# A change to a kernel

A Trainium2 kernel in raw Bass. Each change is traced through the code before it is run; then its result is given, and at the end why.

## The inputs

From the reference program:

~~~python
D_MODEL = 2048
BATCH = 1
SEQ = 256
DEPTH = 1
CHUNK = 64
Q_BLOCK = 128
FOX_HEADS = 8
FOX_HEAD_DIM = 128
FOX_WIDTH = FOX_HEADS * FOX_HEAD_DIM
HG_HEADS = 8
HG_KEY_DIM = 128
HG_VAL_DIM = 128
HG_KW = HG_HEADS * HG_KEY_DIM
HG_VW = HG_HEADS * HG_VAL_DIM
PEER_HEADS = 8
PEER_NKEYS = 128
PEER_EXPERTS = PEER_NKEYS * PEER_NKEYS
PEER_DKEY = 256
PEER_HALF = PEER_DKEY // 2
PEER_TOPK = 16
PEER_TOK_BLOCK = 128
EPS = 1e-6
SPLIT_SIZES = (FOX_WIDTH, FOX_WIDTH, FOX_WIDTH, FOX_HEADS,
               HG_KW, HG_KW, HG_VW, HG_VW,
               D_MODEL, D_MODEL)
N_IN = sum(SPLIT_SIZES)
kernel_name = "fox_hgrn2_peer_gated_hybrid"
_drawn_inputs = setup_inputs
def setup_inputs(seed: int = 0) -> dict:
    key = jax.random.key(seed)
    ks = jax.random.split(key, 16)
    f32 = jnp.float32
    nrm = lambda k, shape, s: (jax.random.normal(k, shape, f32) * s)
    return {
        "x": nrm(ks[0], (BATCH, SEQ, D_MODEL), 1.0),
        "norm1_g": 1.0 + nrm(ks[1], (DEPTH, D_MODEL), 0.02),
        "w_in": nrm(ks[2], (DEPTH, D_MODEL, N_IN), D_MODEL ** -0.5),
        "fox_f_bias": 2.0 + nrm(ks[3], (DEPTH, FOX_HEADS), 0.1),
        "hg_lb_logits": nrm(ks[4], (DEPTH + 1, HG_KW), 0.1),
        "hg_norm_g": 1.0 + nrm(ks[5], (DEPTH, HG_VW), 0.02),
        "w_a_up": nrm(ks[6], (DEPTH, FOX_WIDTH, D_MODEL), FOX_WIDTH ** -0.5),
        "w_b_up": nrm(ks[7], (DEPTH, HG_VW, D_MODEL), HG_VW ** -0.5),
        "w_o": nrm(ks[8], (DEPTH, D_MODEL, D_MODEL), D_MODEL ** -0.5),
        "norm2_g": 1.0 + nrm(ks[9], (DEPTH, D_MODEL), 0.02),
        "peer_wq": nrm(ks[10], (DEPTH, D_MODEL, PEER_HEADS * PEER_DKEY), D_MODEL ** -0.5),
        "peer_keys": nrm(ks[11], (DEPTH, PEER_HEADS, 2, PEER_NKEYS, PEER_HALF), PEER_HALF ** -0.5),
        "peer_u": nrm(ks[12], (DEPTH, PEER_EXPERTS, D_MODEL), D_MODEL ** -0.5),
        "peer_v": nrm(ks[13], (DEPTH, PEER_EXPERTS, D_MODEL), (PEER_HEADS * PEER_TOPK) ** -0.5),
        "norm_f_g": 1.0 + nrm(ks[14], (D_MODEL,), 0.02),
    }
def setup_inputs(seed=0):
    import zlib
    import numpy as np
    out = dict(_drawn_inputs(seed))
    spreads = {}
    factors = {'norm1_g': 4.518,
     'fox_f_bias': 3.882,
     'hg_lb_logits': 8.0,
     'hg_norm_g': 21.357,
     'norm2_g': 64.0,
     'norm_f_g': 7.763}
    for name, (base, spread) in spreads.items():
        noise = np.random.default_rng([zlib.crc32(name.encode()), seed]).standard_normal(out[name].shape)
        drawn = base * np.exp(spread * noise) if base else spread * noise
        out[name] = __import__('jax').numpy.asarray(drawn.astype(out[name].dtype))
    for name, factor in factors.items():
        out[name] = (out[name] * factor).astype(out[name].dtype)
    return out
~~~

## The kernel

This version passes the check below. Parts that the changes do not touch are left out, as marked.

~~~python
import numpy as np
import concourse.bass as bass
from concourse import mybir
from contextlib import ExitStack
P = 128
S = 256
NT = S // P
D = 2048
KD = D // P
H = 8
HW = H * P
GW = 512
# ... lines 13 to 15 left out
TOPK = 16
NSEL = H * TOPK
# ... lines 18 to 25 left out
def units_of(g):
    narrow = G_AUP <= g < G_GB or (G_GB <= g < G_WO and (g - G_GB) % 2)
    return (HW if narrow else D) // P // UK
UNIT0 = [sum(units_of(i) for i in range(g)) for g in range(G_END + 1)]
LEVELS = 8
MASKED = LEVELS - 1
SLOTS = 8
# ... lines 33 to 40 stand in the diff
VHALF = (slice(0, 768), slice(768, DW))
# ... lines 42 to 55 stand in the diff
    uses = [("vectors", 0)] + [(f"h{n}", n % 2) for n in range(4)]
    for lv in range(MASKED):
# ... lines 58 to 60 left out
    for pair in range(4):
# ... lines 62 to 70 left out
def use_number(name):
    half, count = half_of(name), 0
    for other, h in USES:
        count += h == half
# ... lines 75 to 98 stand in the diff
class Chain:
    def __init__(self, engine, sem):
        self.engine, self.sem, self.n, self.turn = engine, sem, 0, 0
    def link(self, instruction):
        self.n += 1
        instruction.then_inc(self.sem, 1)
        self.engine.wait_ge(self.sem, self.n + self.turn)
# ... lines 106 to 110 left out
def build(nc, x, norm1_g, w_in, fox_f_bias, hg_lb_logits, hg_norm_g, w_a_up, w_b_up, w_o, norm2_g,
          peer_wq, peer_keys, peer_u, v_gather, v_dense, norm_f_g, out):
    fp32, u32, f32r = mybir.dt.float32, mybir.dt.uint32, mybir.dt.float32r
    ALU, ACT, AX = mybir.AluOpType, mybir.ActivationFunctionType, mybir.AxisListType
# ... lines 115 to 125 left out
    with ctx:
        def sb(name, shape, dt=fp32):
            return ctx.enter_context(nc.sbuf_tensor(name, shape, dt))
        def sem(name):
            return ctx.enter_context(nc.semaphore(name))
        ident = sb("ident", [P, P])
# ... lines 132 to 134 left out
        wff = sb("wff", [P, KD, H])
# ... lines 136 to 142 left out
        gsum = sb("gsum", [P, 2, H])
# ... lines 144 to 146 left out
        def at(name, kib, shape, dt=fp32):
            return nc.alloc_sbuf_tensor_at(name, [P, *shape], dt, offset=arena_at + int(kib * 1024))
        X = at("X", 0, [NT, D])
# ... lines 150 to 154 left out
        slots = [at(f"slots{j}", kib, [D]) for j, kib in enumerate(ROW_AT)]
# ... lines 156 to 158 left out
        N1 = at("N1", 112, [NT, D])
# ... lines 160 to 162 left out
        h2T_lo = at("h2T_lo", 128, [KD, S], f32r)
        ya_hi = at("ya_hi", 128, [H, S], f32r)
        ya_lo = at("ya_lo", 136, [H, S], f32r)
        V1 = at("V1", 144, [NT * HW])
        T1 = at("T1", 152, [16 * S])
# ... lines 168 to 181 stand in the diff
            lo, room[0] = room[0], room[0] + int(np.prod(shape)) * 4
            assert room[0] <= 16 * 1024
            return nc.alloc_sbuf_tensor_at(name, [P, *shape], dt, offset=arena_at + 96 * 1024 + lo)
        hid_sum = fox_mask[:, :].rearrange("p (t k) -> p t k", t=NT)
# ... lines 186 to 192 stand in the diff
            assert spot[0] <= 12 * 1024
# ... lines 194 to 200 stand in the diff
        o_hg = Z1[:, 0:8 * S].rearrange("p (t f) -> p t f", t=NT)
        hg_v, hg_gate = N1[:, :, 0:HW], N1[:, :, HW:D]
        fqT = Z2[:, 0:8 * S].rearrange("p (h s) -> p h s", h=H)
        fkT = Z2[:, 8 * S:16 * S].rearrange("p (h s) -> p h s", h=H)
        pqT = T2[:, D:2 * D].rearrange("p (a u s) -> p a u s", a=2, s=S)
# ... lines 206 to 223 left out
        iota_p = ff_room[:, S:S + P]
        acc = ctx.enter_context(nc.psum_tensor("acc", [P, 2, 2 * GW], fp32))
        scr = ctx.enter_context(nc.psum_tensor("scr", [P, 2, 2 * GW], fp32))
        vbank = scr[:, 1, 0:GW]
        iota_ps, iota16_ps = vbank[:, 0:P], vbank[:, P:P + TOPK]
# ... lines 229 to 234 stand in the diff
        hi_ready, lo_ready = sem("hi_ready"), sem("lo_ready")
# ... lines 236 to 259 left out
        h_used = sem("h_used")
        shifted, gate_exp, expert_ready = sem("shifted"), sem("gate_exp"), sem("expert_ready")
        granted, granted_w = sem("granted"), sem("granted_w")
# ... lines 263 to 268 stand in the diff
            sem("a_one"), sem("a_dist"), [sem("a_ready0"), sem("a_ready1_pool"), sem("a_ready1_dve"), sem("a_ready1_act")], sem("b_hot_ready"), sem("hot_used"), sem("scattered"))
        start_landed = [sem(f"start_landed{j}") for j in range(CRING)]
# ... lines 271 to 277 left out
        def _(sp):
            sp.dma_start(vec[:, :], hg_lb_logits.rearrange("l (h p) -> (l h) p", p=P)).then_inc(vec_in, 16)
            for t in (1, 0):
                sp.dma_start(X[:, t, :], x_d[:, t, :]).then_inc(x_in[t], 16)
            sp.dma_start(gain1, norm1_g.partition_broadcast(P).rearrange("q l f -> q (l f)")).then_inc(gain1_in, 16)
            def load(src, cols, m, u, wait=True):
# ... lines 284 to 294 left out
            sp.dma_start(wff[:, :, :], w_in_d[:, :, COL_FF:COL_FF + H]).then_inc(small_in, 16)
            sp.dma_start(ff_bias[:, :], fox_f_bias.rearrange("l h -> h l")).then_inc(small_in, 16)
# ... lines 297 to 302 left out
            with sp.Fori(0, 4) as i:
                for m in range(units_of(G_GB)):
                    load(w_in_d, ds(COL_GB + i * GW, GW), m, UNIT0[G_GB] + m + 6 * i)
                for m in range(units_of(G_GB + 1)):
                    load(w_b_d, ds(i * GW, GW), m, UNIT0[G_GB + 1] + m + 6 * i)
            load_loop(G_WO, 4, w_o_d, 0)
# ... lines 309 to 317 stand in the diff
            for n in range(RAWS, BLOCKS):
                sp.wait_ge(v_ready, 2 * (n - RAWS) + 2)
                sp.sem_inc(granted_w, 1)
                load_v(n)
            for n in range(2 * NT):
                t, cols = n // 2, slice(n % 2 * D // 2, (n % 2 + 1) * D // 2)
                sp.wait_ge(y_ready, n + 1)
                sp.dma_start(out_d[:, t, cols], X[:, t, cols]).then_inc(out_done, 16)
            sp.wait_ge(out_done, 16 * 2 * NT)
        @block.gpsimd
        def _(pool):
# ... lines 329 to 358 left out
            for lv in range(LEVELS):
# ... lines 360 to 362 left out
                e_lo, e_up = halves(level[lv % 2], size)
# ... lines 364 to 376 left out
            pool.wait_ge(merged_split, 4)
# ... lines 378 to 385 stand in the diff
                    pool.wait_ge(group_done, G_END)
                if uses_before(q, j):
# ... lines 388 to 421 stand in the diff
                pool.sem_inc(granted, 1)
                pool.indirect_dma_start(starts[s % CRING][:, :], None, v_gather[:, :],
                                        bass.IndirectOffsetOnAxis(ap=expert[:, s // NSEL, s % NSEL:s % NSEL + 1], axis=0)
                                        ).then_inc(start_landed[s % CRING], 16)
        @block.scalar
        def _(act):
            a = nc.scalar
            def hi(g, m, i=0, per=0):
# ... lines 430 to 433 left out
                a.activation(w_hi[:, m % 2, :, :], raw[:, m % 2, :, :], ACT.Copy).then_inc(hi_ready, 1)
# ... lines 435 to 584 left out
            for t in range(NT):
                a.activation(N1[:, t, :], N1[:, t, :], ACT.Copy, scale=stat[:, 3, t:t + 1]).then_inc(h2_ready, 1)
            hi(G_WQ + 1, 2)
            hi(G_WQ + 1, 3)
# ... lines 589 to 634 stand in the diff
                last.then_inc(a_dist, 1)
# ... lines 636 to 681 stand in the diff
                act.wait_ge(v_landed[n % RAWS], 16 * (n // RAWS + 1))
                if n >= 2:
                    act.wait_ge(v_used, 2 * (n - 2) + 2)
# ... lines 685 to 691 stand in the diff
                act.wait_ge(squared, 1 + 4 * NT + n + 1)
# ... lines 693 to 695 left out
        def _(dve):
# ... lines 697 to 699 left out
            for free in (*acc_free, gb_used):
                dve.sem_inc(free, 1)
            for free in (hot_used, scattered):
                dve.sem_inc(free, 2)
# ... lines 704 to 757 left out
            def copy_group(g, to):
                dve.wait_ge(group_done, g + 1)
                src = acc[:, g % 2, :]
                if len(to.shape) == 3:
                    src = src.rearrange("p (t n) -> p t n", t=NT)
# ... lines 763 to 828 left out
            def place(lv):
# ... lines 830 to 837 left out
                for side in range(2):
                    half = scratch(f"{stem}{'ab'[side]}")
                    to = attn[:, side * H:(side + 1) * H, :]
# ... lines 841 to 1084 left out
            def select_part(t, pair, part):
                us, hs = slice(4 * pair, 4 * pair + 4), slice(2 * pair, 2 * pair + 2)
                ks = slice(2 * pair * TOPK, 2 * (pair + 1) * TOPK)
# ... lines 1088 to 1126 left out
                if part == 7:
# ... lines 1128 to 1130 left out
                    v.tensor_copy(expert[:, t, ks], flat).then_inc(expert_ready, 1)
# ... lines 1132 to 1134 left out
            def copy_q(n):
                copy_group(G_WQ + n, T2[:, D + n % 2 * 2 * GW:D + (n % 2 + 1) * 2 * GW])
                copied(G_WQ + n)
                dve.sem_inc(q_copied, 1)
            def copy_scores(n):
                half = scratch(f"score{n}")
                for t in range(NT):
                    link(v.tensor_scalar(scores[t][:, 4 * n:4 * n + 4, :],
                                         scr[:, half, t * GW:(t + 1) * GW].rearrange("p (u n) -> p u n", n=P),
                                         stat[:, 3, t:t + 1], None, ALU.mult))
# ... lines 1145 to 1154 stand in the diff
                                       ).then_inc(row_used[j], 1)
            lo(G_WQ + 1, 0)
# ... lines 1157 to 1186 left out
            copy_q(3)
            later_part(0)
# ... lines 1189 to 1201 stand in the diff
                    token = slice(n * SC + c, n * SC + c + 1)
# ... lines 1203 to 1241 stand in the diff
                        dot(q)
                    if q % FOUR == 1:
                        for n in parts(i):
# ... lines 1245 to 1273 stand in the diff
                dve.wait_ge(start_landed[s % CRING], 16 * (s // CRING + 1))
                if s:
                    dve.wait_ge(x_added, s)
                v.scalar_tensor_tensor(out=X[:, t, 0:CW], in0=starts[s % CRING][:, :], scalar=weight[:, t, k:k + 1],
                                       in1=X[:, t, 0:CW], op0=ALU.mult, op1=ALU.add).then_inc(x_added, 1)
            low_e(0)
            for n in range(BLOCKS):
                dve.wait_ge(v_hi_ready, n + 1)
                for c, cols in enumerate(VHALF):
                    if n:
                        dve.wait_ge(v_used, 2 * (n - 1) + c + 1)
                    v.tensor_tensor(v_lo[:, cols], v_raw[n % RAWS][:, cols], v_hi[:, n % 2, cols].bitcast(fp32),
                                    ALU.subtract).then_inc(v_ready, 1)
# ... lines 1287 to 1302 left out
        def _(pe):
            t_ = nc.tensor
# ... lines 1305 to 1310 left out
            def transposed_unit(g, m, src, i=0, per=0):
# ... lines 1312 to 1316 left out
                for k in range(UK):
                    kk = m * UK + k
                    for f in range(FB):
                        to, cols = acc[:, g % 2, f * S:(f + 1) * S], slice(f * P, (f + 1) * P)
# ... lines 1321 to 1327 left out
            def natural_unit(g, m, src, i=0, per=0):
# ... lines 1329 to 1333 left out
                for k in range(UK):
                    kk = m * UK + k
                    for t in range(NT):
                        to, cols = acc[:, g % 2, t * GW:(t + 1) * GW], slice(t * P, (t + 1) * P)
# ... lines 1338 to 1354 left out
            def transpose_norm(name, n):
                half = enter(name)
                for k in range(4):
                    for t in range(NT):
                        at0 = k * S + t * P
# ... lines 1360 to 1398 left out
            to = scr[0:H, half, 0:S]
# ... lines 1400 to 1418 left out
            def hg_output(t):
                half = enter(f"o{t}")
                for h in range(H):
                    to, cols = scr[:, half, h * P:(h + 1) * P], slice(h * P, (h + 1) * P)
# ... lines 1423 to 1431 left out
            def logits(pair):
                half = enter(f"qk{pair}")
                for b in range(2):
                    h = 2 * pair + b
                    for t in range(NT):
                        at0, width = b * GW + (0, P)[t], (t + 1) * P
                        to = scr[:, half, at0:at0 + width]
# ... lines 1439 to 1540 left out
            def turn_ij(t):
                if t:
                    pe.wait_ge(gateT_ready, t)
                pe.wait_ge(expert_ready, 4 * t + 4)
# ... lines 1545 to 1581 stand in the diff
                e_cols = slice(n % 2 * P, (n % 2 + 1) * P)
                for c in range(2):
                    pe.wait_ge(v_ready, 2 * n + c + 1)
                    for t in range(NT):
                        flat = (acc, scr)[t][:, :, :].rearrange("p a n -> p (a n)")
                        eh, el = e_hi[:, n // 2 % 2, t, e_cols], e_lo[:, n // 2 % 2, t, e_cols]
                        for at0, end in VPIECES[c]:
                            to, cols = flat[:, at0:end], slice(at0, end)
# ... lines 1590 to 1614 left out
~~~

## The check

Each version is built for the chip and then run in the instruction-level simulator with its race detector on. The run must end, and the outputs must be finite and agree with the reference within bounds. A version can fail by a data race, a semaphore race, a deadlock, NaN or inf, wrong values, a read of memory that it has not written, or a refusal by the build. The simulator fills memory that was never written with NaN and refuses most reads of bytes that still belong to an earlier tile. The race detector takes semaphore waits and drains, with what follows from them, as order. Queue order serves between TensorE's matmuls and transposes, except in the row-tile case below; on another engine it does not order a compute instruction's write after an earlier compute instruction's read, whatever the distance. It also counts as data races, when nothing orders them, two engines on one PSUM bank and 32-partition quadrant, reads included; two matmuls from different row tiles of one tiling mode into one bank and quadrant; and two Pool instructions in which different Q7 cores both read or both write the same 16 partitions, the cores being counted from each operand's start partition. A wait on an engine's compute instruction covers its earlier compute instructions. Most reads of SBUF or PSUM bytes last written under another tensor's name are refused, padding included.

## Change 1, to the kernel above

~~~diff
--- before.py
+++ after.py
@@ -33,8 +33,12 @@
 GATHERS = NT * NSEL
 FOUR = 4
 GROUPS = GATHERS // FOUR
-ROW_AT = (24, 152, 32, 40, 48, 56, 64, 72, 80, 88)
-LAST_TEN = 124
+ROW_AT = (24, 152, 32, 40, 48, 56, 64, 72, 80, 88, 112, 160, 188)
+FIRST_TEN, LAST_TEN = 10, 124
+LAST_EIGHT = 204
+LATE_ROWS = (6, 7, 8, 11, 12, 9, 10)
+PHASES = (0, NSEL, NSEL + NSEL // 2, GATHERS)
+HALF = P // 2
 SC = 4
 CW = 640
 DW = D - CW
@@ -42,14 +46,17 @@
 VPIECES = (((0, 512), (512, 768)), ((768, 1024), (1024, DW)))
 BLOCKS = P
 BATCHES = P // SC
+SCATTERS = NT * BATCHES
+IN_GATHERS = SCATTERS - BATCHES // 2
 CRING = 5
 RAWS = 3
 PIECES = 4
-SPREAD_FROM, SPREAD_TWICE = 35, 57
+SPREAD_FROM, SPREAD_TWICE = 35, 43
 IJ_GROUP = 45
 ACT_WEIGHTS = SPREAD_TWICE - SPREAD_FROM
-AHEAD_FROM = 47
-PLACES = 8
+AHEAD_FROM, AHEAD = 60, 2
+PLACE_AT = (109.5, 184, 160, 162, 164, 166, 188, 190, 192, 194)
+PLACES = len(PLACE_AT)
 NEG = -1.0e30
 TANH_A, TANH_B = 0.7978845608028654, 0.044715
 def scratch_uses():
@@ -75,24 +82,32 @@
         if other == name:
             return count
 def on_pool(q):
-    return q % FOUR == FOUR - 1 and FOUR <= q < GATHERS - 1
+    return q % FOUR == FOUR - 1 and FOUR <= q < GATHERS - 1 and q != NSEL - 1
+def phase_of(q):
+    return (q >= PHASES[1]) + (q >= PHASES[2])
 def buffer_of(q):
     if q < FOUR:
         return q
     if q < LAST_TEN:
-        return (q - FOUR) % len(ROW_AT)
-    return 2 + (q - LAST_TEN) % SLOTS
+        return (q - FOUR) % FIRST_TEN
+    if q < LAST_EIGHT:
+        return 2 + (q - LAST_TEN) % SLOTS
+    return LATE_ROWS[(q - LAST_EIGHT) % len(LATE_ROWS)]
 def uses_before(q, j):
     return sum(buffer_of(p) == j for p in range(q))
 def spread(g):
-    twice = 2 * max(0, g - SPREAD_TWICE)
-    first = max(0, min(g, SPREAD_TWICE) - SPREAD_FROM) + twice
-    return range(min(BATCHES, first), min(BATCHES, first + (g >= SPREAD_FROM) + (g >= SPREAD_TWICE)))
+    def until(g):
+        late = GROUPS - SPREAD_TWICE
+        return (max(0, min(g, SPREAD_TWICE) - SPREAD_FROM)
+                + max(0, g - SPREAD_TWICE) * (IN_GATHERS - SPREAD_TWICE + SPREAD_FROM) // late)
+    return range(until(g), until(g + 1))
+def weighted_first(n):
+    return n < IN_GATHERS and (n < ACT_WEIGHTS or n % 2 == 0)
 def parts(g):
     first = 3 + g + (g + 3) // 4
     return range(min(56, first), min(56, first + 1 + (g % 4 == 0)))
 def maker(n):
-    return "dve" if n % PLACES == 7 else "act" if n % PLACES == 3 else "pool"
+    return "act" if n < AHEAD or n == 12 else "dve" if n == 9 else "pool"
 def halves(a, size):
     blocks = a.rearrange("p (n u h) -> p n u h", u=2, h=size // 2)
     return blocks[:, :, 0, :], blocks[:, :, 1, :]
@@ -168,14 +183,13 @@
         T2 = at("T2", 168, [16 * S])
         A2 = at("A2", 184, [3 * HW])
         masks = at("masks", 196, [LEVELS, P])
-        weight_of1 = at("weight_of1", 32, [P, P])
-        weight_of = [[at(f"weight_of0_{q}", kib, [P // PIECES, P]) for q, kib in enumerate((16, 128, 144, 168))],
-                     [weight_of1[:, q * P // PIECES:(q + 1) * P // PIECES, :] for q in range(PIECES)]]
+        weight_of0 = [at(f"weight_of0_{q}", kib, [P // PIECES, P]) for q, kib in enumerate((16, 128, 144, 168))]
+        weight_of1 = at("weight_of1", 32, [2, P, HALF])
         v_raw = [at(f"v_raw{n}", kib, [DW]) for n, kib in enumerate((112, 117.5, 105))]
         v_hi, v_lo = at("v_hi", 184, [2, DW], f32r), at("v_lo", 160, [DW], f32r)
         e_hi, e_lo = at("e_hi", 97, [2, NT, 2 * P], f32r), at("e_lo", 101, [2, NT, 2 * P], f32r)
         gain_f = at("gain_f", 16, [D])
-        starts = [at(f"starts{n}", kib, [CW]) for n, kib in enumerate((123, 125.5, 195, 197.5, 165.5))]
+        starts = [at(f"starts{n}", kib, [CW]) for n, kib in enumerate((123, 125.5, 197.5, 195, 165.5))]
         ff_room = at("ff_room", 200, [2 * KB])
         room = [0]
         def carve(name, *shape, dt=fp32):
@@ -186,7 +200,7 @@
         weight, gate, hid = carve("weight", NT, NSEL), carve("gate", NSEL), carve("hid", 2, NSEL)
         ijT, gateT = carve("ijT", NT, 2, P), carve("gateT", NT, P)
         hot_a, hot_b = carve("hot_a", 2, SC, P), carve("hot_b", 2, SC, P)
-        hot_a1 = [at(f"hot_a1_{n}", kib, [SC, P]) for n, kib in enumerate((160, 162, 164, 166, 184, 188, 190, 192))]
+        hot_a1 = [at(f"hot_a1_{n}", kib, [SC, P]) for n, kib in enumerate(PLACE_AT)]
         spot = [0]
         def spare(name, *shape, dt=fp32):
             lo, spot[0] = spot[0], spot[0] + int(np.prod(shape)) * 4
@@ -194,7 +208,8 @@
             return nc.alloc_sbuf_tensor_at(name, [P, *shape], dt, offset=arena_at + 184 * 1024 + lo)
         topv, topf, topi = spare("topv", 16, TOPK), spare("topf", 16, TOPK), spare("topi", 16, TOPK, dt=u32)
         best = spare("best", NT, NSEL)
-        expert = at("expert", 200, [NT, NSEL], u32)
+        expert, expert_twice = at("expert", 200, [NT, NSEL], u32), at("expert_twice", 201.5, [2, HALF], u32)
+        turned = wff[:, :, :].rearrange("p k h -> p (k h)")
         bpos, bposf, rest = spare("bpos", 3, NSEL, dt=u32), spare("bposf", 3, NSEL), spare("rest", 2 * P)
         ij = spare("ij", NT, 2, NSEL)
         q_hg, k_hg = Z1[:, 0:8 * S], Z1[:, 8 * S:16 * S]
@@ -229,6 +244,7 @@
         topf_ps = vbank[:, 144:208].rearrange("p (h c k) -> p h c k", h=2, c=2)
         top_second = vbank[:, 208:240].rearrange("p (h k) -> p h k", h=2)
         bpos_ps = vbank[:, 240:304].bitcast(u32).rearrange("p (c m) -> p c m", c=2)
+        hid_ps = scr[:, 0, 2 * P:3 * P]
         ij_ps, expert_ps = vbank[:, 304:336], vbank[:, 336:368]
         x_in, gain1_in, vec_in, small_in = [sem("x_in0"), sem("x_in1")], sem("gain1_in"), sem("vec_in"), sem("small_in")
         raw_landed = [sem("raw_landed0"), sem("raw_landed1")]
@@ -263,6 +279,7 @@
         row_landed = [sem(f"row_landed{j}") for j in range(len(ROW_AT))]
         row_used = [sem(f"row_used{j}") for j in range(len(ROW_AT))]
         h2_rows, product_ready = sem("h2_rows"), sem("product_ready")
+        experts_in, rows_in, half_folded, hid_landed = [sem(f"experts_in{p}") for p in range(4)], sem("rows_in"), sem("half_folded"), sem("hid_landed")
         tanh_in, tanh_ready, weight_ready = sem("tanh_in"), sem("tanh_ready"), sem("weight_ready")
         ij_landed, ij_ready, gate_landed, gateT_ready = sem("ij_landed"), sem("ij_ready"), sem("gate_landed"), sem("gateT_ready")
         a_one, a_dist, a_ready, b_hot_ready, hot_used, scattered = (
@@ -309,9 +326,26 @@
             load_loop(G_WQ, 4, wq_d, 0)
             def load_v(n):
                 sp.dma_start(v_raw[n % RAWS][:, :], v_dense[:, n, :]).then_inc(v_landed[n % RAWS], 16)
+            def double_experts(pair):
+                sp.wait_ge(expert_ready, 4 + pair + 1)
+                ks = slice(2 * pair * TOPK, 2 * (pair + 1) * TOPK)
+                cs = slice(pair * TOPK, (pair + 1) * TOPK)
+                for u in range(2):
+                    for r in range(2):
+                        sp.dma_start(expert_twice[r * HALF:(r + 1) * HALF, u, cs].rearrange("p (h k) -> p h k", h=2),
+                                     expert[u * HALF:(u + 1) * HALF, 1, ks].rearrange(
+                                         "p (h r k) -> p h r k", h=2, r=2)[:, :, r, :]).then_inc(experts_in[pair], 16)
+            double_experts(0)
+            double_experts(1)
+            sp.wait_ge(product_ready, sum(map(on_pool, range(NSEL))))
+            for r in range(2):
+                sp.dma_start(N1[r * HALF:(r + 1) * HALF, 0, :], N1[0:HALF, 1, :]).then_inc(rows_in, 16)
+            sp.wait_ge(rows_in, 32)
+            sp.dma_start(N1[0:HALF, 1, :], N1[HALF:P, 1, :]).then_inc(rows_in, 16)
+            double_experts(2)
+            double_experts(3)
             sp.wait_ge(h_used, 1)
             load_v(0)
-            sp.wait_ge(h_used, 2)
             load_v(1)
             sp.wait_ge(scattered, 2 + NT * P // SC)
             load_v(2)
@@ -378,8 +412,15 @@
             pool.dma_start(gain2, norm2_g.partition_broadcast(P).rearrange("q l f -> q (l f)")).then_inc(gain2_in, 16)
             def gather(q):
                 t, k, j = q // NSEL, q % NSEL, buffer_of(q)
-                if k % (2 * TOPK) == 0:
+                index = expert_twice[:, k // HALF, k % HALF:k % HALF + 1] if t else expert[:, 0, k:k + 1]
+                if t == 0 and k % (2 * TOPK) == 0:
                     pool.wait_ge(expert_ready, q // (2 * TOPK) + 1)
+                if t and k < HALF and k % TOPK == 0:
+                    pool.wait_ge(experts_in[k // TOPK], 64)
+                if j == 10 and not uses_before(q, j):
+                    pool.wait_ge(product_ready, sum(map(on_pool, range(PHASES[2]))))
+                if j == 12 and not uses_before(q, j):
+                    pool.wait_ge(ij_ready, NT)
                 if q == 0:
                     pool.wait_ge(group_done, G_WQ)
                 if q == 2 * FOUR:
@@ -388,34 +429,40 @@
                     pool.wait_ge(row_used[j], uses_before(q, j))
                 pool.sem_inc(granted, 1)
                 pool.indirect_dma_start(slots[j][:, :], None, u_rows,
-                                        bass.IndirectOffsetOnAxis(ap=expert[:, t, k:k + 1], axis=0)
+                                        bass.IndirectOffsetOnAxis(ap=index, axis=0)
                                         ).then_inc(row_landed[j], 16)
             def product(q):
                 j = buffer_of(q)
                 pool.wait_ge(row_landed[j], 16 * (uses_before(q, j) + 1))
-                g.tensor_tensor(slots[j][:, :], slots[j][:, :], N1[:, q // NSEL, :], ALU.mult).then_inc(product_ready, 1)
+                if q >= NSEL:
+                    pool.wait_ge(rows_in, (32, 48)[phase_of(q) - 1])
+                g.tensor_tensor(slots[j][:, :], slots[j][:, :], N1[:, phase_of(q) // 2, :], ALU.mult
+                                ).then_inc(product_ready, 1)
             pool.wait_ge(h2_ready, NT)
             for n in range(GROUPS):
                 for q in range(FOUR * n, FOUR * n + FOUR):
                     gather(q)
                 if on_pool(FOUR * n - 1):
                     product(FOUR * n - 1)
-            pool.wait_ge(ij_ready, 2)
-            for n in range(PLACES, BATCHES):
+            for j in (11, 12):
+                pool.wait_ge(row_used[j], uses_before(GATHERS, j))
+            for n in range(AHEAD, BATCHES // 2):
                 if maker(n) == "pool":
-                    pool.wait_ge(hot_used, 2 + BATCHES + n - PLACES + 1)
+                    if n >= PLACES:
+                        pool.wait_ge(hot_used, 2 + IN_GATHERS + n - PLACES + 1)
                     pool.sem_inc(granted, 1)
                     for c in range(SC):
-                        last = g.tensor_scalar(hot_a1[n % PLACES][:, c, :], iota_p, ijT[:, 1, 0, n * SC + c:n * SC + c + 1],
+                        token = HALF + n * SC + c
+                        last = g.tensor_scalar(hot_a1[n % PLACES][:, c, :], iota_p, ijT[:, 1, 0, token:token + 1],
                                                None, ALU.is_equal)
                     last.then_inc(a_ready[1], 1)
-            pool.wait_ge(h_used, 2)
+            pool.wait_ge(h_used, 1)
             for s in range(NT * NSEL):
                 if s == NSEL:
                     pool.wait_ge(v_used, 2 * P // PIECES)
                     pool.dma_start(gain_f[:, :], norm_f_g.rearrange("(l f) -> l f", l=1).partition_broadcast(P)
                                    .rearrange("q l f -> q (l f)")).then_inc(gain_f_in, 16)
-                if s == CRING - 1:
+                if s == CRING - 2:
                     pool.wait_ge(scattered, 2 + NT * P // SC)
                 if s >= CRING:
                     pool.wait_ge(x_added, s - CRING + 1)
@@ -589,46 +636,47 @@
             with act.Fori(0, 2) as i:
                 for m in range(4):
                     hi(G_WQ + 2, m, i, 4)
-            def rows_to_psum(t):
+            def rows_to_psum(phase):
                 act.wait_ge(h2_ready, NT)
-                if t:
-                    for q in range(NSEL - SLOTS, NSEL):
+                if phase:
+                    act.wait_ge(rows_in, (32, 48)[phase - 1])
+                    for q in range(PHASES[phase] - SLOTS, PHASES[phase]):
                         if not on_pool(q):
                             act.wait_ge(row_used[buffer_of(q)], uses_before(q + 1, buffer_of(q)))
                 for half in range(2):
-                    if t == 0:
+                    if phase == 0:
                         act.wait_ge(acc_free[half], 1 + G_END // 2)
-                    a.activation(acc[:, half, :], N1[:, t, half * 2 * GW:(half + 1) * 2 * GW], ACT.Copy
+                    a.activation(acc[:, half, :], N1[:, phase // 2, half * 2 * GW:(half + 1) * 2 * GW], ACT.Copy
                                  ).then_inc(h2_rows, 1)
             def sum_product(q):
                 act.wait_ge(product_ready, sum(map(on_pool, range(q + 1))))
                 row = slots[buffer_of(q)][:, :]
                 a.activation(row, row, ACT.Copy, accum_out=hid_sum[:, q // NSEL, q % NSEL:q % NSEL + 1]
                              ).then_inc(row_used[buffer_of(q)], 1)
-            def weight_curves(t):
-                act.wait_ge(shifted, t + 1)
-                a.activation(gate[:, :], gate[:, :], ACT.Exp).then_inc(gate_exp, 1)
-                act.wait_ge(tanh_in, t + 1)
+            def weight_curves(w):
+                if w < NT:
+                    act.wait_ge(shifted, w + 1)
+                    a.activation(gate[:, :], gate[:, :], ACT.Exp).then_inc(gate_exp, 1)
+                act.wait_ge(tanh_in, w + 1)
                 a.activation(hid[:, 0, :], hid[:, 0, :], ACT.Tanh).then_inc(tanh_ready, 1)
-            def scatter_out(t, n):
-                act.wait_ge(hot_used, 2 + t * BATCHES + n + 1)
-                src = scr[:, n % 2, SC * P:2 * SC * P].rearrange("p (s a) -> p s a", a=P)
-                tokens = slice(n * SC, (n + 1) * SC)
-                if t:
-                    a.activation(weight_of1[:, :, tokens].rearrange("p a s -> p s a"), src, ACT.Copy
+            def scatter_out(m):
+                act.wait_ge(hot_used, 2 + m + 1)
+                src = scr[:, m % 2, SC * P:2 * SC * P].rearrange("p (s a) -> p s a", a=P)
+                if m >= BATCHES:
+                    if m == BATCHES:
+                        for j in range(2, 6):
+                            act.wait_ge(row_used[j], uses_before(GATHERS, j))
+                    u, at0 = divmod((m - BATCHES) * SC, HALF)
+                    a.activation(weight_of1[:, u, :, at0:at0 + SC].rearrange("p a s -> p s a"), src, ACT.Copy
                                  ).then_inc(scattered, 1)
                     return
                 for q in range(PIECES):
                     w = P // PIECES
-                    to = weight_of[t][q][:, :, tokens].rearrange("p a s -> p s a")
+                    to = weight_of0[q][:, :, m * SC:(m + 1) * SC].rearrange("p a s -> p s a")
                     last = a.activation(to, src[:, :, q * w:(q + 1) * w], ACT.Copy)
                 last.then_inc(scattered, 1)
-            def hot_first(t, n):
-                if t == 0:
-                    act.wait_ge(hot_used, 1 + n)
-                elif n >= PLACES:
-                    act.wait_ge(hot_used, 2 + BATCHES + n - PLACES + 1)
-                to = hot_a1[n % PLACES][:, :, :] if t else hot_a[:, n % 2, :, :]
+            def one_hots(to, m, last_ready):
+                t, n = divmod(m, BATCHES)
                 for c in range(SC):
                     last = a.activation(to[:, c, :], iota_p, ACT.Abs, scale=-1.0,
                                         bias=ijT[:, t, 0, n * SC + c:n * SC + c + 1])
@@ -636,46 +684,60 @@
                 made[0] += 1
                 act.wait_ge(a_dist, made[0])
                 last = a.activation(to, to, ACT.Relu, scale=-1.0, bias=1.0)
-                if t == 0 and n < ACT_WEIGHTS:
+                if weighted_first(m):
                     last.then_inc(a_one, 1)
-                    act.wait_ge(a_one, n + 1)
+                    weighed[0] += 1
+                    act.wait_ge(a_one, weighed[0])
                     for c in range(SC):
                         last = a.activation(to[:, c, :], to[:, c, :], ACT.Copy,
-                                            scale=gateT[:, 0, n * SC + c:n * SC + c + 1])
-                last.then_inc(a_ready[3 if t else 0], 1)
-            made = [0]
+                                            scale=gateT[:, t, n * SC + c:n * SC + c + 1])
+                last.then_inc(last_ready, 1)
+            def hot_first(m):
+                if m == BATCHES:
+                    act.wait_ge(gateT_ready, 2)
+                act.wait_ge(hot_used, 1 + m)
+                one_hots(hot_a[:, m % 2, :, :], m, a_ready[0])
+            def hot_late(n):
+                if n >= PLACES:
+                    act.wait_ge(hot_used, 2 + IN_GATHERS + n - PLACES + 1)
+                one_hots(hot_a1[n % PLACES][:, :, :], IN_GATHERS + n, a_ready[3])
+            made, weighed = [0], [0]
             rows_to_psum(0)
             for i in range(GROUPS):
                 if i == GROUPS // 2 - 1:
                     rows_to_psum(1)
+                if i == PHASES[2] // FOUR:
+                    rows_to_psum(2)
                 if on_pool(FOUR * i + FOUR - 1):
                     sum_product(FOUR * i + FOUR - 1)
-                if i == GROUPS // 2 + 1:
-                    weight_curves(0)
+                for w in range(NT):
+                    if i == PHASES[w + 1] // FOUR + 1:
+                        weight_curves(w)
                 if i == SPREAD_FROM:
                     act.wait_ge(gateT_ready, 1)
-                    hot_first(0, 0)
-                for n in spread(i):
-                    if n + 1 < BATCHES:
-                        hot_first(0, n + 1)
-                    scatter_out(0, n)
+                    hot_first(0)
+                for m in spread(i):
+                    if m + 1 < IN_GATHERS:
+                        hot_first(m + 1)
+                    scatter_out(m)
                 if i == AHEAD_FROM:
                     act.wait_ge(ij_ready, 2)
-                if AHEAD_FROM <= i < AHEAD_FROM + PLACES:
-                    hot_first(1, i - AHEAD_FROM)
-            weight_curves(1)
-            for n in range(BATCHES):
-                if n + 6 < BATCHES and n + 6 >= PLACES and maker(n + 6) == "act":
-                    hot_first(1, n + 6)
-                scatter_out(1, n)
+                if AHEAD_FROM <= i < AHEAD_FROM + AHEAD:
+                    hot_late(i - AHEAD_FROM)
+            weight_curves(2)
+            for n in range(BATCHES // 2):
+                if AHEAD <= n + 4 < BATCHES // 2 and maker(n + 4) == "act":
+                    hot_late(n + 4)
+                scatter_out(IN_GATHERS + n)
             act.wait_ge(scattered, 2 + NT * P // SC)
             def high_e(pair):
                 if pair >= 2:
                     act.wait_ge(v_used, 4 * pair - 4)
                 q, at0 = 2 * pair // (P // PIECES), 2 * pair % (P // PIECES)
-                for t in range(NT):
-                    last = a.activation(e_hi[:, pair % 2, t, :],
-                                        weight_of[t][q][:, at0:at0 + 2, :].rearrange("p a s -> p (a s)"), ACT.Copy)
+                a.activation(e_hi[:, pair % 2, 0, :],
+                             weight_of0[q][:, at0:at0 + 2, :].rearrange("p a s -> p (a s)"), ACT.Copy)
+                last = a.activation(e_hi[:, pair % 2, 1, :].rearrange("p (a u s) -> p u a s", a=2, u=2),
+                                    weight_of1[:, :, 2 * pair:2 * pair + 2, :], ACT.Copy)
                 last.then_inc(e_hi_ready, 1)
             high_e(0)
             for n in range(BLOCKS):
@@ -685,7 +747,7 @@
                 a.activation(v_hi[:, n % 2, :], v_raw[n % RAWS][:, :], ACT.Copy).then_inc(v_hi_ready, 1)
                 if n % 2 and n + 1 < BLOCKS:
                     high_e((n + 1) // 2)
-            junk = weight_of[1][0][:, :, :].rearrange("p a s -> p (a s)")[:, 0:D]
+            junk = weight_of1[:, 0, :, :].rearrange("p a s -> p (a s)")[:, 0:D]
             for n in range(NT):
                 act.wait_ge(y_summed, n + 1)
                 a.activation(junk, X[:, n, :], ACT.Square, accum_out=stat[:, 0, n:n + 1]).then_inc(squared, 1)
@@ -1145,10 +1207,14 @@
                 dve.sem_inc(scr_free[half], 1)
             def dot(q):
                 t, k, j = q // NSEL, q % NSEL, buffer_of(q)
-                row = N1[:, t, :]
-                if q >= FOUR and k >= 2:
-                    dve.wait_ge(h2_rows, 2 * t + 2)
+                phase = phase_of(q)
+                if q >= FOUR and q - PHASES[phase] >= 2:
+                    dve.wait_ge(h2_rows, 2 * phase + 2)
                     row = acc[:, :, :].rearrange("p a n -> p (a n)")
+                else:
+                    if phase:
+                        dve.wait_ge(rows_in, (32, 48)[phase - 1])
+                    row = N1[:, phase // 2, :]
                 dve.wait_ge(row_landed[j], 16 * (uses_before(q, j) + 1))
                 v.scalar_tensor_tensor(out=slots[j][:, :], in0=slots[j][:, :], scalar=1.0, in1=row,
                                        op0=ALU.mult, op1=ALU.mult, accum_out=hid_sum[:, t, k:k + 1]
@@ -1189,13 +1255,16 @@
             later_part(1)
             copy_scores(3)
             v.tensor_copy(iota_ps, iota_p)
+            v.tensor_copy(turned[:, 0:HALF], ident[:, HALF:P])
+            v.tensor_copy(turned[:, HALF:P], ident[:, 0:HALF])
             link(v.tensor_copy(iota16_ps, iota16[:, :]))
             later_part(2)
-            def hot_second(t, n):
-                dve.wait_ge(hot_used, t * BATCHES + 1 + n)
-                if t == 0 and n < ACT_WEIGHTS:
+            def hot_second(m):
+                t, n = divmod(m, BATCHES)
+                dve.wait_ge(hot_used, 1 + m)
+                if weighted_first(m):
                     v.tensor_tensor(hot_b[:, n % 2, :, :], iota_ps.unsqueeze(1).to_broadcast([P, SC, P]),
-                                    ijT[:, 0, 1, n * SC:(n + 1) * SC].unsqueeze(2).to_broadcast([P, SC, P]),
+                                    ijT[:, t, 1, n * SC:(n + 1) * SC].unsqueeze(2).to_broadcast([P, SC, P]),
                                     ALU.is_equal).then_inc(b_hot_ready, 1)
                     return
                 for c in range(SC):
@@ -1203,39 +1272,49 @@
                     last = v.tensor_scalar(hot_b[:, n % 2, c, :], iota_ps, ijT[:, t, 1, token], gateT[:, t, token],
                                            ALU.is_equal, ALU.mult)
                 last.then_inc(b_hot_ready, 1)
-            def hot_first(n):
-                dve.wait_ge(hot_used, 2 + BATCHES + n - PLACES + 1)
+            def hot_late(n):
+                if n >= PLACES:
+                    dve.wait_ge(hot_used, 2 + IN_GATHERS + n - PLACES + 1)
+                tokens = slice(HALF + n * SC, HALF + (n + 1) * SC)
                 v.tensor_tensor(hot_a1[n % PLACES][:, :, :], iota_ps.unsqueeze(1).to_broadcast([P, SC, P]),
-                                ijT[:, 1, 0, n * SC:(n + 1) * SC].unsqueeze(2).to_broadcast([P, SC, P]),
+                                ijT[:, 1, 0, tokens].unsqueeze(2).to_broadcast([P, SC, P]),
                                 ALU.is_equal).then_inc(a_ready[2], 1)
-            def weights(t):
+            def weights(w):
+                t = min(w, 1)
                 for j in range(len(ROW_AT)):
-                    dve.wait_ge(row_used[j], uses_before((t + 1) * NSEL, j))
-                g3 = gate[:, :].rearrange("p (h k) -> p h k", h=H)
-                b3 = best[:, t, :].rearrange("p (h k) -> p h k", h=H)
-                v.tensor_tensor(g3, b3, b3[:, :, 0:1].to_broadcast([P, H, TOPK]), ALU.subtract).then_inc(shifted, 1)
-                dve.wait_ge(gate_exp, t + 1)
-                link(v.tensor_reduce(gsum[:, 0, :], g3, AX.X, ALU.add))
-                link(v.reciprocal(gsum[:, 1, :], gsum[:, 0, :]))
-                link(v.tensor_tensor(g3, g3, gsum[:, 1, :].unsqueeze(2).to_broadcast([P, H, TOPK]), ALU.mult))
-                z, w = hid_sum[:, t, :], hid[:, 0, :]
-                link(v.tensor_tensor(w, z, z, ALU.mult))
-                link(v.tensor_scalar(w, w, TANH_A * TANH_B, TANH_A, ALU.mult, ALU.add))
-                v.tensor_tensor(w, w, z, ALU.mult).then_inc(tanh_in, 1)
-                dve.wait_ge(tanh_ready, t + 1)
-                link(v.scalar_tensor_tensor(out=hid[:, 1, :], in0=w, scalar=1.0, in1=z, op0=ALU.add, op1=ALU.mult))
+                    if uses_before(PHASES[w + 1], j):
+                        dve.wait_ge(row_used[j], uses_before(PHASES[w + 1], j))
+                if w < NT:
+                    g3 = gate[:, :].rearrange("p (h k) -> p h k", h=H)
+                    b3 = best[:, t, :].rearrange("p (h k) -> p h k", h=H)
+                    v.tensor_tensor(g3, b3, b3[:, :, 0:1].to_broadcast([P, H, TOPK]), ALU.subtract).then_inc(shifted, 1)
+                    dve.wait_ge(gate_exp, w + 1)
+                    link(v.tensor_reduce(gsum[:, 0, :], g3, AX.X, ALU.add))
+                    link(v.reciprocal(gsum[:, 1, :], gsum[:, 0, :]))
+                    link(v.tensor_tensor(g3, g3, gsum[:, 1, :].unsqueeze(2).to_broadcast([P, H, TOPK]), ALU.mult))
+                z, h = hid_sum[:, 0, :], hid[:, 0, :]
+                if w:
+                    dve.wait_ge(hid_landed, w)
+                    z = hid[:, 1, :]
+                    link(v.tensor_copy(z, hid_ps))
+                link(v.tensor_tensor(h, z, z, ALU.mult))
+                link(v.tensor_scalar(h, h, TANH_A * TANH_B, TANH_A, ALU.mult, ALU.add))
+                v.tensor_tensor(h, h, z, ALU.mult).then_inc(tanh_in, 1)
+                dve.wait_ge(tanh_ready, w + 1)
+                link(v.scalar_tensor_tensor(out=hid[:, 1, :], in0=h, scalar=1.0, in1=z, op0=ALU.add, op1=ALU.mult))
                 v.scalar_tensor_tensor(out=weight[:, t, :], in0=hid[:, 1, :], scalar=0.5, in1=gate[:, :],
                                        op0=ALU.mult, op1=ALU.mult).then_inc(weight_ready, 1)
-                dve.wait_ge(weight_ready, t + 1)
+                dve.wait_ge(weight_ready, w + 1)
             def copy_ij(t):
                 dve.wait_ge(ij_landed, t + 1)
                 v.tensor_copy(ijT[:, t, :, :], scr[:, 0, 0:2 * P].rearrange("p (c s) -> p c s", c=2)
                               ).then_inc(ij_ready, 1)
                 dve.wait_ge(ij_ready, t + 1)
-            def copy_gate(t):
-                dve.wait_ge(gate_landed, t + 1)
-                v.tensor_copy(gateT[:, t, :], scr[:, 0, 0:P]).then_inc(gateT_ready, 1)
-                dve.wait_ge(gateT_ready, t + 1)
+            def copy_gate(w):
+                dve.wait_ge(gate_landed, w + 1)
+                tokens = slice(HALF if w == 2 else 0, P)
+                v.tensor_copy(gateT[:, min(w, 1), tokens], scr[:, 0, tokens]).then_inc(gateT_ready, 1)
+                dve.wait_ge(gateT_ready, w + 1)
             for i in range(GROUPS):
                 for q in range(FOUR * i, FOUR * i + FOUR):
                     if q >= FOUR and not on_pool(q):
@@ -1245,29 +1324,33 @@
                             later_part(n)
                 if i == GROUPS // 2 - 1:
                     copy_ij(0)
-                if i == GROUPS // 2 + 1:
-                    weights(0)
-                    dve.sem_inc(h_used, 1)
-                if i == GROUPS // 2 + 2:
-                    copy_gate(0)
+                for w in range(NT):
+                    if i == PHASES[w + 1] // FOUR + 1:
+                        weights(w)
+                    if i == PHASES[w + 1] // FOUR + 2:
+                        copy_gate(w)
                 if i == IJ_GROUP:
                     copy_ij(1)
-                for n in spread(i):
-                    hot_second(0, n)
-            weights(1)
+                for m in spread(i):
+                    hot_second(m)
+            weights(2)
             dve.sem_inc(h_used, 1)
-            copy_gate(1)
-            for n in range(BATCHES):
-                if n + 6 < BATCHES and n + 6 >= PLACES and maker(n + 6) == "dve":
-                    hot_first(n + 6)
-                hot_second(1, n)
+            copy_gate(2)
+            for n in range(BATCHES // 2):
+                if n + 4 < BATCHES // 2 and maker(n + 4) == "dve":
+                    hot_late(n + 4)
+                hot_second(IN_GATHERS + n)
             def low_e(pair):
                 dve.wait_ge(e_hi_ready, pair + 1)
                 q, at0 = 2 * pair // (P // PIECES), 2 * pair % (P // PIECES)
-                for t in range(NT):
-                    last = v.tensor_tensor(e_lo[:, pair % 2, t, :],
-                                           weight_of[t][q][:, at0:at0 + 2, :].rearrange("p a s -> p (a s)"),
-                                           e_hi[:, pair % 2, t, :].bitcast(fp32), ALU.subtract)
+                v.tensor_tensor(e_lo[:, pair % 2, 0, :],
+                                weight_of0[q][:, at0:at0 + 2, :].rearrange("p a s -> p (a s)"),
+                                e_hi[:, pair % 2, 0, :].bitcast(fp32), ALU.subtract)
+                blocks = "p (a u s) -> p u a s"
+                last = v.tensor_tensor(e_lo[:, pair % 2, 1, :].rearrange(blocks, a=2, u=2),
+                                       weight_of1[:, :, 2 * pair:2 * pair + 2, :],
+                                       e_hi[:, pair % 2, 1, :].bitcast(fp32).rearrange(blocks, a=2, u=2),
+                                       ALU.subtract)
                 last.then_inc(e_ready, 1)
             def add_start(s):
                 t, k = s // NSEL, s % NSEL
@@ -1545,37 +1628,57 @@
                 for c in range(2):
                     last = t_.transpose(scr[:, 0, c * P:(c + 1) * P], ij[:, t, c, :], ident[:, :])
                 last.then_inc(ij_landed, 1)
-            def turn_gate(t):
-                pe.wait_ge(ij_ready, t + 1)
-                pe.wait_ge(weight_ready, t + 1)
-                t_.transpose(scr[:, 0, 0:P], weight[:, t, :], ident[:, :]).then_inc(gate_landed, 1)
-            def scatter(t, n):
-                pe.wait_ge(scattered, t * BATCHES + 1 + n)
-                if t == 0:
-                    pe.wait_ge(a_ready[0], n + 1)
-                elif n < PLACES:
-                    pe.wait_ge(a_ready[3], n + 1)
+            def turn_gate(w):
+                pe.wait_ge(ij_ready, min(w, 1) + 1)
+                pe.wait_ge(weight_ready, w + 1)
+                t_.transpose(scr[:, 0, 0:P], weight[:, min(w, 1), :], ident[:, :]).then_inc(gate_landed, 1)
+            def fold_hid(w):
+                pe.wait_ge(ij_ready, NT)
+                pe.wait_ge(gateT_ready, w)
+                for j in range(len(ROW_AT)):
+                    if uses_before(PHASES[w + 1], j):
+                        pe.wait_ge(row_used[j], uses_before(PHASES[w + 1], j))
+                for r in range(2):
+                    rows = slice(r * HALF, (r + 1) * HALF)
+                    to = hid_ps.rearrange("p (h r k) -> p h r k", h=H, r=2)[:, :, r, :]
+                    for u in range(w):
+                        last = t_.matmul(to, (ident if u == r else turned)[rows, :],
+                                         hid_sum[rows, 1, u * HALF:(u + 1) * HALF].rearrange("p (h k) -> p h k", h=H),
+                                         start=u == 0, stop=u == w - 1)
+                    if r == 0:
+                        last.then_inc(half_folded, 1)
+                        pe.wait_ge(half_folded, w)
+                last.then_inc(hid_landed, 1)
+            def scatter(m):
+                pe.wait_ge(scattered, 1 + m)
+                n = m - IN_GATHERS
+                if m < IN_GATHERS:
+                    pe.wait_ge(a_ready[0], m + 1)
                 else:
                     by = maker(n)
-                    earlier = sum(maker(m) == by for m in range(PLACES, n + 1))
-                    pe.wait_ge(a_ready[("pool", "dve", "act").index(by) + 1], earlier + (PLACES if by == "act" else 0))
-                pe.wait_ge(b_hot_ready, t * BATCHES + 1 + n)
+                    pe.wait_ge(a_ready[("pool", "dve", "act").index(by) + 1],
+                               sum(maker(e) == by for e in range(n + 1)))
+                pe.wait_ge(b_hot_ready, 1 + m)
                 for c in range(SC):
-                    last = t_.matmul(scr[:, n % 2, (SC + c) * P:(SC + c + 1) * P], hot_b[:, n % 2, c, :],
-                                     hot_a1[n % PLACES][:, c, :] if t else hot_a[:, n % 2, c, :],
+                    last = t_.matmul(scr[:, m % 2, (SC + c) * P:(SC + c + 1) * P], hot_b[:, m % 2, c, :],
+                                     hot_a[:, m % 2, c, :] if m < IN_GATHERS else hot_a1[n % PLACES][:, c, :],
                                      start=True, stop=True)
                 last.then_inc(hot_used, 1)
             pe.wait_ge(scr_free[0], use_number("score2"))
             pe.wait_ge(scr_free[1], use_number("score3"))
             turn_ij(0)
             turn_gate(0)
-            for n in range(BATCHES):
-                if n == spread(IJ_GROUP)[0]:
+            for m in range(IN_GATHERS):
+                if m == spread(IJ_GROUP)[0]:
                     turn_ij(1)
-                scatter(0, n)
-            turn_gate(1)
-            for n in range(BATCHES):
-                scatter(1, n)
+                if m == spread(PHASES[2] // FOUR + 1)[0]:
+                    fold_hid(1)
+                    turn_gate(1)
+                scatter(m)
+            fold_hid(2)
+            turn_gate(2)
+            for m in range(IN_GATHERS, SCATTERS):
+                scatter(m)
             pe.wait_ge(scattered, 2 + NT * P // SC)
             for n in range(BLOCKS):
                 pe.wait_ge(e_ready, n // 2 + 1)
~~~

### Trace

1. The hunks, in order.
- Constants: slots 10, 11, 12 at 112, 160, 188 KiB; `PHASES` = (0, 128, 192, 256); `IN_GATHERS` = 48; ten places.
- `on_pool`, `buffer_of`, `spread`, `maker` reindexed.
- `weight_of1` becomes [2, 128, 64]; two `starts` swap; `expert_twice` at 201.5; `turned` views `wff`; `hid_ps` = `scr[:, 0, 256:384]`.
- New semaphores `experts_in`, `rows_in`, `half_folded`, `hid_landed`.
- SP: index DMAs and three N1 DMAs; the `h_used` 2 wait goes.
- Pool: new gather waits, late one-hots, `h_used` 1, `scattered` wait at s = 3.
- ACT and DVE: three phases, flat scatter index m.
- PE: `fold_hid`, three `turn_gate` calls.

2. Index mapping. `expert_twice[r*64+p, u, H*8+k]` receives `expert[u*64+p, 1, H*16+r*8+k]`. Phase 1 (u = 0) reads `N1[:, 0]`, filled with tokens 0..63 twice; phase 2 reads `N1[:, 1]`, whose lower half receives its upper half. In `fold_hid`, `ident[rows]` keeps partition r*64+p when u == r; `turned[64+j, j]` and `turned[j, 64+j]` are 1, so the other case swaps halves. The output column is (H, r, k), shape [128, 8, 8], as is the rhs free shape. Tokens and columns agree.

3. `experts_in[pair]` gets four DMAs, 64, and Pool waits 64 at q = 128, 144, 160, 176, the full count. `expert_twice` spans 201.5 to 202; `expert` ends at 201 and `iota_p` (floats 256:384 of `ff_room`) at 201.5. Other views of `ff_room` are left out.

4. Is `N1[:, 0]` overwritten under a reader? SP waits `product_ready` 30, products 7..123. Product 123 follows gathers 124..127 and their `row_used` waits, which cover dots 0..3 and, through `h2_rows` 2, `rows_to_psum(0)`. The third DMA is issued after `sp.wait_ge(rows_in, 32)`, so 32 can only mean the first two DMAs. Pool, ACT and DVE wait 32 or 48 before reading.

5. Slot 10 covers `N1[:, 0]` and is first filled at q = 210, after `product_ready` for products below 192. Dots 128, 129 and `rows_to_psum(1)` (via dot 130's `h2_rows` 4) are behind the `row_used` waits of gathers 136..138. Nothing reads it later as N1.

6. Slot 12 is 188–196. The `spare` layout: `topv`, `topf`, `topi` 184–187, `best` 187–188, `bpos`, `bposf`, `rest` 188–192, `ij` 192–194. `pool.wait_ge(ij_ready, NT)` at q = 208 follows `turn_ij(1)` and all DVE selection; `best` is spared for `weights(1)`. Slot 11 (160–168, upper T1) has no wait of its own at q = 207; Pool has by then passed `experts_in[3]`, behind `expert_ready` 8. The views on T1 are left out.

7. Places. The carved room ends at 96 + 1 + 0.5 + 1 + 2 + 1 + 4 + 4 = 109.5, so place 0 is 109.5–111.5, below slot 10. Place 1 (184–186) is written at i = 61 after `ij_ready` 2. Places 2..8 lie in slots 11 and 12; Pool waits their final `row_used`. DVE's place 9 follows `weights(2)`, which waits every slot. Reuse: n = 10 waits `hot_used` 51, the value after scatter 48; n = 12 waits 53, scatter 50. `a_ready[3]` counts 1, 2, 3 for n = 0, 1, 12.

8. `weight_of1[:, 0]` is 32–64, slots 2..5, last used at q = 196..199; `scatter_out(32)` at i = 56 waits for them. `weight_of1[:, 1]` is 64–96, first written at m = 48, after `tanh_in` 3, which DVE raises behind all `row_used` waits. `high_e` and `low_e` map (u, a, s) to column a*128 + u*64 + s, with three free dims.

9. PSUM. `hid_ps` shares the first bank of `scr` with the ij and gate transposes; scatters use columns 512:1024, other banks. `fold_hid(1)` waits `ij_ready` 2 and `gateT_ready` 1, `fold_hid(2)` waits `gateT_ready` 2, so no DVE read overlaps. The r = 0 and r = 1 matmuls are different row tiles in one bank: `pe.wait_ge(half_folded, w)` separates them. The Trainium skill, "PSUM — Partial Sum Buffer", states that a starting matmul clears the bank's written-bits but not its data; r = 0 has finished accumulating before r = 1 starts, so its sums survive. `turn_gate(w)` waits `weight_ready`, after DVE's copy of `hid_ps`. All 128 columns are written before that copy.

10. `turned` is written by DVE after `copy_q(3)`, whose `group_done` wait covers the earlier reads of `wff`; PE reads it behind `ij_ready` 2, a later DVE instruction. `hid_sum[:, 1, 0:64]` is complete at the `row_used` waits for q < 192.

11. Weights. For w = 1 tokens 64..127 fold to zero, finite, and batches 32..47 use tokens 0..63 only. `copy_gate(2)` rewrites only tokens 64..127. `gate` keeps tile 1's normalised values for w = 2. `hid[:, 1]` is rewritten after the `weight_ready` wait; `weight[:, 1]` after `gate_landed` 2. `hot_first(32)` waits `gateT_ready` 2, which also covers `ijT[:, 1]`.

12. Can the waits close a cycle? `until` gives 11 at g = 45, 17 at 48, 19 at 49, 48 at 64. PE reaches `fold_hid(1)` at m = 19 after scatter 18, fed by ACT and DVE at i = 48. DVE's `weights(1)` and ACT's `weight_curves(1)` both sit at i = 49 ahead of that group's scatters; `sum_product(199)` needs gathers 200..203, freed by q = 192..195. Gathers 204..206 need dots 200..202, at the head of DVE's i = 50. In the seven-slot ring, gathers 4n..4n+3 need q ≤ 4n−4, all issued earlier. `rows_to_psum(1)` needs `expert_ready` 6 through SP; the passing code ends its 56 parts at g = 41 (3 + 41 + 11 = 55), and at eight parts a pair the sixth increment falls at g = 28. The body of `later_part` is left out. No cycle appears.

13. Removed waits. `h_used` now has one increment, after `weights(2)`, so `load_v(0)`, `load_v(1)` (112–123) and `starts` 0, 1 follow every use of slot 10 and `N1[:, 1]`. `starts[2]` at 197.5–200 meets no place; `starts[3]` (195–197.5) overlaps place 9, and the `scattered` wait at s = 3 precedes it. `v_raw[2]` over place 0 is loaded behind the same count.

14. Each new overlap traced is closed by a printed wait, and the mapping reproduces the earlier result. The riskiest new access is the pair of 64-row matmuls into one bank, closed by `pe.wait_ge(half_folded, w)`; next is slot 11's first gather, covered by `experts_in[3]`. The version is expected to pass.

Verdict before the run: it passes the check (chance of passing: 76 in 100).

### Result

The version passed the check. It also gave the right result on a Trainium2 chip.

## Why change 1 passed

A near version failed with a data race:

~~~text
PsumBankConflict: PSUM bank conflict (core 0): PE WRITE(scr) and the earlier PE WRITE(scr) both use PSUM bank 4, partitions 0-31, and nothing orders them: the earlier instruction is PE instruction #6061 and engine PE is only synchronized with PE instructions through #6052. PSUM collision: two Tensor Engine matmuls from different row tiles (stationary operands at SBUF partitions 0 and 64, tiling mode 64x128) write the same PSUM bank quadrant (partitions 0-127 and 0-127) without ordering. The PE array runs different row tiles of one tiling mode concurrently; on trn2 this is NRT error 1004 (PSUM_COLLISION) at 4 or more fp32 columns per matmul and silently wrong sums at 1-2 columns.
[cut]
~~~

From that version to this one:

~~~diff
--- before.py
+++ after.py
@@ -280,5 +280,5 @@
         row_used = [sem(f"row_used{j}") for j in range(len(ROW_AT))]
         h2_rows, product_ready = sem("h2_rows"), sem("product_ready")
-        experts_in, rows_in, hid_landed = [sem(f"experts_in{p}") for p in range(4)], sem("rows_in"), sem("hid_landed")
+        experts_in, rows_in, half_folded, hid_landed = [sem(f"experts_in{p}") for p in range(4)], sem("rows_in"), sem("half_folded"), sem("hid_landed")
         tanh_in, tanh_ready, weight_ready = sem("tanh_in"), sem("tanh_ready"), sem("weight_ready")
         ij_landed, ij_ready, gate_landed, gateT_ready = sem("ij_landed"), sem("ij_ready"), sem("gate_landed"), sem("gateT_ready")
@@ -1646,4 +1646,7 @@
                                          hid_sum[rows, 1, u * HALF:(u + 1) * HALF].rearrange("p (h k) -> p h k", h=H),
                                          start=u == 0, stop=u == w - 1)
+                    if r == 0:
+                        last.then_inc(half_folded, 1)
+                        pe.wait_ge(half_folded, w)
                 last.then_inc(hid_landed, 1)
             def scatter(m):
~~~

The most exposed new access is in `fold_hid`. For r = 0 and r = 1 the stationary operand is `(ident if u == r else turned)[rows, :]`, 64 rows starting at partition 0 and at partition 64. These are two row tiles. Each matmul writes 64 columns of `hid_ps = scr[:, 0, 2 * P:3 * P]` on all 128 partitions, in one bank.

The Trainium skill, "PSUM — Partial Sum Buffer", states that different row tiles must not write one bank at once, and that software has to order them. The near version's message agrees with it. It names `scr`, bank 4, stationary operands at partitions 0 and 64, and tiling mode 64x128. It does not name `fold_hid`, so #6061 is likely the last r = 0 matmul of a fold.

The passing version adds `last.then_inc(half_folded, 1)` on that matmul and `pe.wait_ge(half_folded, w)`. The count is 1 in `fold_hid(1)` and 2 in `fold_hid(2)`, so r = 1 starts after r = 0 completes. The start flag of r = 1 clears bits, not the finished sums. The r = 0 matmuls of `fold_hid(2)` follow r = 1 of `fold_hid(1)` through `hid_landed` and `gateT_ready` 2. The near version on a chip: not run.

The trace in hindsight. Step 9 decided it: it named the two row tiles in one bank and closed them with `pe.wait_ge(half_folded, w)`, the wait the near version lacks.

Several steps rested on left-out lines: step 3 (views of `ff_room`), step 4 (where dots 0..3 run), step 6 (views on T1 under slot 11), step 10 (the reads of `wff`) and step 12 (a guess of eight parts a pair in `later_part`). The pass settles these doubts for the checked run: no race or stale read was reported, and the waits did not deadlock.

To carry over. When a change adds matmuls of one tiling mode whose stationary operands start at partitions 0 and 64 and whose outputs share a PSUM bank and quadrant, check for a TensorE wait from which the completion of the last matmul of one row tile follows, or an explicit drain, before the other. Queue order does not separate row tiles of one tiling mode.
